# Retiming of the weight-piece splits around phase boundaries, filler matmuls on the tensor engine, reordered last tiles of each mLSTM head, finer output stores

A Trainium2 kernel in raw Bass, reviewed for correctness before it was run.

## The reference

~~~python
import math
import jax, jax.numpy as jnp
from jax import lax
import numpy as np
D_MODEL = 2048
BATCH = 1
SEQ = 256
DEPTH = 1
DEC_BATCH = 8
DEC_SEQ = 4
PAST_LEN = 2048
PAGE_SIZE = 128
D_MIX = D_MODEL
D_MLSTM = D_MIX // 2
N_HEADS = 4
HEAD_DIM = D_MLSTM // N_HEADS
D_CONV = D_MIX - D_MLSTM
CONV_WIDTH = 31
D_FF = 5632
CHUNK = 64
EPS = 1e-6
FFN_RES = 0.5
D_IN = 4 * D_MLSTM + 2 * D_CONV + 2 * N_HEADS
kernel_name = "hymba_mlstm_conformerconv_macaron_step"
def rmsnorm(x, g):
    xf = x.astype(jnp.float32)
    y = xf * lax.rsqrt(jnp.mean(xf * xf, axis=-1, keepdims=True) + EPS)
    return (y * g.astype(jnp.float32)).astype(x.dtype)
def layernorm(x, g, b):
    xf = x.astype(jnp.float32)
    mu = jnp.mean(xf, axis=-1, keepdims=True)
    var = jnp.mean(jnp.square(xf - mu), axis=-1, keepdims=True)
    y = (xf - mu) * lax.rsqrt(var + EPS)
    return (y * g.astype(jnp.float32) + b.astype(jnp.float32)).astype(x.dtype)
def swiglu(x, w_gate, w_up, w_down):
    return (jax.nn.silu(x @ w_gate) * (x @ w_up)) @ w_down
def mlstm_chunkwise(q, k, v, ig, lf, C0, n0, m0):
    B, T, H, Dh = q.shape
    L = math.gcd(T, CHUNK)
    nc = T // L
    def to_chunks(a):
        return jnp.moveaxis(a.reshape((B, nc, L) + a.shape[2:]), 1, 0)
    mask = jnp.tril(jnp.ones((L, L), dtype=bool))
    def step(carry, inp):
        C, n, m = carry
        qc, kc, vc, igc, lfc = inp
        bt = jnp.cumsum(lfc, axis=1).transpose(0, 2, 1)
        it = igc.transpose(0, 2, 1)
        D = bt[..., :, None] - bt[..., None, :] + it[..., None, :]
        D = jnp.where(mask, D, -jnp.inf)
        inter = bt + m[..., None]
        m_t = jnp.maximum(inter, jnp.max(D, axis=-1))
        w_intra = jnp.exp(D - m_t[..., None])
        w_inter = jnp.exp(inter - m_t)
        s = jnp.einsum('blhd,bshd->bhls', qc, kc) * w_intra
        num = (jnp.einsum('bhls,bshd->blhd', s, vc)
               + jnp.einsum('blhd,bhde->blhe', qc, C) * w_inter.transpose(0, 2, 1)[..., None])
        den = jnp.sum(s, axis=-1) + jnp.einsum('blhd,bhd->bhl', qc, n) * w_inter
        denom = jnp.maximum(jnp.abs(den), jnp.exp(-m_t))
        h = num / denom.transpose(0, 2, 1)[..., None]
        m_new = m_t[..., -1]
        g_state = jnp.exp(bt[..., -1] + m - m_new)
        g_keys = jnp.exp(bt[..., -1:] - bt + it - m_new[..., None])
        C_new = g_state[..., None, None] * C + jnp.einsum('bhs,bshd,bshe->bhde', g_keys, kc, vc)
        n_new = g_state[..., None] * n + jnp.einsum('bhs,bshd->bhd', g_keys, kc)
        return (C_new, n_new, m_new), h
    xs = (to_chunks(q), to_chunks(k), to_chunks(v), to_chunks(ig), to_chunks(lf))
    (C, n, m), hs = lax.scan(step, (C0, n0, m0), xs)
    h = jnp.moveaxis(hs, 0, 1).reshape(B, T, H, Dh)
    return h, C, n, m
def conformer_conv(a, b, conv_state, w_dw, b_dw, g_ln, b_ln):
    u = a * jax.nn.sigmoid(b)
    up = jnp.concatenate([conv_state.astype(u.dtype), u], axis=1)
    y = lax.conv_general_dilated(up, w_dw[:, None, :].astype(u.dtype), window_strides=(1,),
                                 padding='VALID', dimension_numbers=('NWC', 'WIO', 'NWC'),
                                 feature_group_count=D_CONV) + b_dw
    y = jax.nn.silu(layernorm(y, g_ln, b_ln))
    return y, up[:, -(CONV_WIDTH - 1):, :]
def layer(x, C0, n0, m0, conv0, p):
    B, T, _ = x.shape
    x = x + FFN_RES * rmsnorm(swiglu(rmsnorm(x, p['g_ffn1_pre']), p['w_ffn1_gate'], p['w_ffn1_up'],
                                     p['w_ffn1_down']), p['g_ffn1_post'])
    h = rmsnorm(x, p['g_mix_pre'])
    proj = h @ p['w_in']
    sizes = [D_MLSTM] * 4 + [D_CONV] * 2 + [N_HEADS] * 2
    cuts = np.cumsum(sizes)[:-1].tolist()
    q, k, v, o, ga, gb, ig, fg = jnp.split(proj, cuts, axis=-1)
    f32 = jnp.float32
    qh = q.astype(f32).reshape(B, T, N_HEADS, HEAD_DIM)
    kh = k.astype(f32).reshape(B, T, N_HEADS, HEAD_DIM) * (HEAD_DIM ** -0.5)
    vh = v.astype(f32).reshape(B, T, N_HEADS, HEAD_DIM)
    i_pre = ig.astype(f32) + p['b_igate'].astype(f32)
    log_f = jax.nn.log_sigmoid(fg.astype(f32) + p['b_fgate'].astype(f32))
    hm, C, n, m = mlstm_chunkwise(qh, kh, vh, i_pre, log_f, C0.astype(f32), n0.astype(f32), m0.astype(f32))
    hm = (jax.nn.sigmoid(o.astype(f32)) * hm.reshape(B, T, D_MLSTM)).astype(x.dtype)
    hc, conv_new = conformer_conv(ga, gb, conv0, p['w_dw'], p['b_dw'], p['g_conv_ln'], p['b_conv_ln'])
    mix = jnp.concatenate([hm, hc.astype(x.dtype)], axis=-1) @ p['w_out']
    x = x + rmsnorm(mix, p['g_mix_post'])
    x = x + FFN_RES * rmsnorm(swiglu(rmsnorm(x, p['g_ffn2_pre']), p['w_ffn2_gate'], p['w_ffn2_up'],
                                     p['w_ffn2_down']), p['g_ffn2_post'])
    return x, C, n, m, conv_new
def setup_inputs(seed: int = 0) -> dict:
    key = jax.random.key(seed)
    ks = iter(jax.random.split(key, 40))
    nrm = lambda shape, s: jax.random.normal(next(ks), shape, jnp.float32) * s
    gain = lambda shape: 1.0 + nrm(shape, 0.05)
    Lr = DEPTH
    b_f = jnp.broadcast_to(jnp.linspace(3.0, 6.0, N_HEADS, dtype=jnp.float32), (Lr, N_HEADS)) + nrm((Lr, N_HEADS), 0.01)
    return {
        "x_prompt": nrm((BATCH, SEQ, D_MODEL), 1.0),
        "x_sample": nrm((DEC_BATCH, DEC_SEQ, D_MODEL), 1.0),
        "state_mlstm_C": nrm((Lr, DEC_BATCH, N_HEADS, HEAD_DIM, HEAD_DIM), 0.1),
        "state_mlstm_n": nrm((Lr, DEC_BATCH, N_HEADS, HEAD_DIM), 0.1),
        "state_mlstm_m": nrm((Lr, DEC_BATCH, N_HEADS), 1.0),
        "state_conv": nrm((Lr, DEC_BATCH, CONV_WIDTH - 1, D_CONV), 0.5),
        "g_ffn1_pre": gain((Lr, D_MODEL)),
        "w_ffn1_gate": nrm((Lr, D_MODEL, D_FF), D_MODEL ** -0.5),
        "w_ffn1_up": nrm((Lr, D_MODEL, D_FF), D_MODEL ** -0.5),
        "w_ffn1_down": nrm((Lr, D_FF, D_MODEL), D_FF ** -0.5),
        "g_ffn1_post": gain((Lr, D_MODEL)),
        "g_mix_pre": gain((Lr, D_MODEL)),
        "w_in": nrm((Lr, D_MODEL, D_IN), D_MODEL ** -0.5),
        "b_igate": nrm((Lr, N_HEADS), 0.1),
        "b_fgate": b_f,
        "w_dw": nrm((Lr, CONV_WIDTH, D_CONV), CONV_WIDTH ** -0.5),
        "b_dw": nrm((Lr, D_CONV), 0.02),
        "g_conv_ln": gain((Lr, D_CONV)),
        "b_conv_ln": nrm((Lr, D_CONV), 0.02),
        "w_out": nrm((Lr, D_MIX, D_MODEL), D_MIX ** -0.5),
        "g_mix_post": gain((Lr, D_MODEL)),
        "g_ffn2_pre": gain((Lr, D_MODEL)),
        "w_ffn2_gate": nrm((Lr, D_MODEL, D_FF), D_MODEL ** -0.5),
        "w_ffn2_up": nrm((Lr, D_MODEL, D_FF), D_MODEL ** -0.5),
        "w_ffn2_down": nrm((Lr, D_FF, D_MODEL), D_FF ** -0.5),
        "g_ffn2_post": gain((Lr, D_MODEL)),
    }
def reference(x_prompt, x_sample, state_mlstm_C, state_mlstm_n, state_mlstm_m, state_conv,
              g_ffn1_pre, w_ffn1_gate, w_ffn1_up, w_ffn1_down, g_ffn1_post,
              g_mix_pre, w_in, b_igate, b_fgate, w_dw, b_dw, g_conv_ln, b_conv_ln, w_out, g_mix_post,
              g_ffn2_pre, w_ffn2_gate, w_ffn2_up, w_ffn2_down, g_ffn2_post):
    sdt = state_mlstm_C.dtype
    Bp = x_prompt.shape[0]
    xp, xs = x_prompt, x_sample
    Cp_l, np_l, mp_l, cp_l = [], [], [], []
    Cs_l, ns_l, ms_l, cs_l = [], [], [], []
    for l in range(DEPTH):
        p = {
            'g_ffn1_pre': g_ffn1_pre[l], 'w_ffn1_gate': w_ffn1_gate[l], 'w_ffn1_up': w_ffn1_up[l],
            'w_ffn1_down': w_ffn1_down[l], 'g_ffn1_post': g_ffn1_post[l],
            'g_mix_pre': g_mix_pre[l], 'w_in': w_in[l], 'b_igate': b_igate[l], 'b_fgate': b_fgate[l],
            'w_dw': w_dw[l], 'b_dw': b_dw[l], 'g_conv_ln': g_conv_ln[l], 'b_conv_ln': b_conv_ln[l],
            'w_out': w_out[l], 'g_mix_post': g_mix_post[l],
            'g_ffn2_pre': g_ffn2_pre[l], 'w_ffn2_gate': w_ffn2_gate[l], 'w_ffn2_up': w_ffn2_up[l],
            'w_ffn2_down': w_ffn2_down[l], 'g_ffn2_post': g_ffn2_post[l],
        }
        C0 = jnp.zeros((Bp, N_HEADS, HEAD_DIM, HEAD_DIM), jnp.float32)
        n0 = jnp.zeros((Bp, N_HEADS, HEAD_DIM), jnp.float32)
        m0 = jnp.zeros((Bp, N_HEADS), jnp.float32)
        conv0 = jnp.zeros((Bp, CONV_WIDTH - 1, D_CONV), xp.dtype)
        xp, Cp, npp, mp, cp = layer(xp, C0, n0, m0, conv0, p)
        xs, Cs, ns, ms, cs = layer(xs, state_mlstm_C[l], state_mlstm_n[l], state_mlstm_m[l], state_conv[l], p)
        Cp_l.append(Cp.astype(sdt)); np_l.append(npp.astype(sdt)); mp_l.append(mp.astype(sdt)); cp_l.append(cp.astype(sdt))
        Cs_l.append(Cs.astype(sdt)); ns_l.append(ns.astype(sdt)); ms_l.append(ms.astype(sdt)); cs_l.append(cs.astype(sdt))
    return (xp, xs,
            jnp.stack(Cp_l), jnp.stack(np_l), jnp.stack(mp_l), jnp.stack(cp_l),
            jnp.stack(Cs_l), jnp.stack(ns_l), jnp.stack(ms_l), jnp.stack(cs_l))
_drawn_inputs = setup_inputs
def setup_inputs(seed=0):
    import zlib
    import numpy as np
    out = dict(_drawn_inputs(seed))
    spreads = {}
    factors = {'b_dw': 3.473, 'b_conv_ln': 7.614, 'g_ffn2_post': 3.455}
    for name, (base, spread) in spreads.items():
        noise = np.random.default_rng([zlib.crc32(name.encode()), seed]).standard_normal(out[name].shape)
        drawn = base * np.exp(spread * noise) if base else spread * noise
        out[name] = __import__('jax').numpy.asarray(drawn.astype(out[name].dtype))
    for name, factor in factors.items():
        out[name] = (out[name] * factor).astype(out[name].dtype)
    return out
~~~

## The kernel before

This version passed the check below.

Parts that the change does not touch are left out, as marked.

~~~python
from contextlib import ExitStack
import concourse.bass as bass
import concourse.mybir as mybir
import numpy as np
F32 = mybir.dt.float32
F32R = mybir.dt.float32r
ALU = mybir.AluOpType
ACT = mybir.ActivationFunctionType
AX_X = mybir.AxisListType.X
P = 128
D_MODEL = 2048
D_FF = 5632
SEQ = 256
NB, NT = 8, 4
NS = NB * NT
TOK = SEQ + NS
H, DH = 4, 256
DC = DH // P
D_MLSTM = H * DH
D_CONV = D_MODEL - D_MLSTM
TAPS = 31
HIST = TAPS - 1
EPS = 1e-6
XC = D_MODEL // P
CC = D_CONV // P
CH = 8
SLOTS = 4
PIECE = CH * P
FF_HALVES = (24, 20)
HEAD_TILES = 12
LOOK = 3
SQ_BUFS = 2
START_SPLITS = {0: 0, 1: 1, 2: 2, 3: 6, 4: 10}
NEXT_SPLITS = {3: 0, 4: 10}
UP_PIECES = [2 * n * XC // CH for n in FF_HALVES]
DOWN_PIECES = [XC * n // CH for n in FF_HALVES]
FFN_PIECES = sum(UP_PIECES) + sum(DOWN_PIECES)
FFN_TILES = sum(2 * n + XC for n in FF_HALVES)
GATE_P, GATE_T = FFN_PIECES, FFN_TILES
HEAD_P, HEAD_T = GATE_P + XC // CH, GATE_T + 1
OUT_P, OUT_T = HEAD_P + H * HEAD_TILES * XC // CH, HEAD_T + H * HEAD_TILES
FFN2_P, FFN2_T = OUT_P + XC * XC // CH, OUT_T + XC
PIECES = FFN2_P + FFN_PIECES
GAINS = ("g_ffn1_pre", "g_ffn1_post", "g_mix_pre", "g_mix_post", "g_ffn2_pre", "g_ffn2_post")
V_TAP = len(GAINS) * XC
V_BDW = V_TAP + CC * TAPS
V_GLN = V_BDW + CC
V_BLN = V_GLN + CC
VEC = V_BLN + CC
R_BM, R_EM, R_GK, R_WI, ROWS = 0, TOK, 2 * TOK, 3 * TOK, 3 * TOK + NS
PADT = 1 + SEQ + NB * (1 + NT)
UP_W = HIST + SEQ + NB * (HIST + NT)
NEW_C = HIST * (1 + NB)
# ... lines 54 to 67 left out
def hybrid_layer_kernel(nc, stream, x_in, vecs, gate_vec, c_in, n_in, conv_in,
                        y_out, cp_out, np_out, cs_out, ns_out, m_out, conv_out):
    with ExitStack() as ctx:
        def sb(name, shape, dt=F32):
            return ctx.enter_context(nc.sbuf_tensor(name, shape, dt))
        def sem(name):
            return ctx.enter_context(nc.semaphore(name))
# ... lines 75 to 109 left out
        C = place("C", [P, NB, DC, DH])
# ... lines 111 to 148 left out
        bank = [ctx.enter_context(nc.psum_tensor(f"bank{i}", [P, 512], F32)) for i in range(8)]
# ... lines 150 to 209 left out
        def _(sp):
            sp.dma_start(vec[:, :], vecs).then_inc(vec_landed, 16)
            for what, n in (("w", 0), ("x", 0), ("w", 1), ("w", 2), ("x", 1), ("w", 3), ("x", 2), ("x", 3)):
                if what == "w":
                    sp.dma_start(raw[:, n, :], stream[n]).then_inc(landed[n], 16)
                else:
                    sp.dma_start(x[:, 4 * n:4 * n + 4, :], x_in[:, 4 * n:4 * n + 4, :]).then_inc(x_landed[n], 16)
            with sp.Fori(1, PIECES // SLOTS) as m:
                for s in range(SLOTS):
                    sp.wait_ge(lo_ready[s % 2], m * 2 + (s // 2 - 1))
                    sp.dma_start(raw[:, s, :], stream[m * SLOTS + s]).then_inc(landed[s], 16)
            for g in range(PIECES // SLOTS * SLOTS, PIECES):
                sp.wait_ge(lo_ready[g % 2], g // 2 - 1)
                sp.dma_start(raw[:, g % SLOTS, :], stream[g]).then_inc(landed[g % SLOTS], 16)
            for c in range(0, XC, 4):
                sp.wait_ge(x_new, 2 * XC + c + 4)
                sp.dma_start(y_out[:, c:c + 4, :], x[:, c:c + 4, :]).then_inc(out_stored, 16)
            sp.wait_ge(out_stored, 16 * (XC // 4))
            sp.wait_ge(stored, 32 + 48 * H)
            sp.wait_ge(small_stored, 32)
        @block.tensor
        def _(pe):
            def tile_start(T, per, i):
                if i is not None or T >= 4:
                    pe.wait_ge(tile_evicted, at(T - 3, per, i))
            def piece_start(g, per, i):
                pe.wait_ge(lo_ready[g % 2], at(g // 2 + 1, per // 2, i))
            def multiply(T, g, j, k, mov_hi, mov_lo, first, last):
                out = bank[T % 4][:, 0:TOK]
                wh = whi[:, g % SLOTS, j * P:(j + 1) * P]
# ... lines 240 to 243 left out
            def project(T, g, tper, gper, i, x_from=None, between=None):
                tile_start(T, tper, i)
                for n in range(XC // CH):
                    piece_start(g + n, gper, i)
                    for j in range(CH):
# ... lines 249 to 252 left out
                        if j == CH - 1:
                            last.then_inc(piece_done, 1)
                        if between is not None:
                            between(k)
            def project_two(T, g, x_from):
                tile_start(T, 0, None)
                tile_start(T + 1, 0, None)
                for n in range(XC // CH):
                    for j in range(CH):
                        k = n * CH + j
                        pe.wait_ge(x_ready, x_from + k + 1)
                        for t in range(2):
                            if j == 0:
                                piece_start(g + 2 * t + n, 0, None)
                            last = multiply(T + t, g + 2 * t + n, j, k, xh, xl, k == 0, k == XC - 1)
                            if t == 0 and n == 0 and j == CH - 1:
                                last.then_inc(piece_done, 1)
                last.then_inc(piece_done, 3)
            def column_sums(out, src):
                pe.matmul(out, ones[:, :], src, start=True, stop=True).then_inc(norm_sum, 1)
            def down(T, g, per_tile, tiles, n_chunks, tper, gper, i, h_from):
                for f in range(tiles * n_chunks):
                    t, k = divmod(f, n_chunks)
                    if k == 0:
                        tile_start(T + t, tper, i)
# ... lines 278 to 281 left out
                    if f % CH == CH - 1:
                        last.then_inc(piece_done, 1)
            def ffn(g, T, h_from, x_from, norm_at):
                for half, n in enumerate(FF_HALVES):
# ... lines 286 to 296 left out
                    T, g = T + 2 * n, g + UP_PIECES[half]
                    tiles = 4 if half == 0 else 8
                    with pe.Fori(0, XC // tiles) as i:
                        down(T, g, 0, tiles, n, tiles, tiles * n // CH, i, h_from)
                    T, g, h_from = T + XC, g + DOWN_PIECES[half], h_from + n
                return g, T
            pe.wait_ge(consts_ready, 1)
            ffn(0, 0, 0, 0, 1)
            pe.wait_ge(ssq_added, SQ_BUFS + XC)
            column_sums(bank[4][:, 0:TOK], ssq[:, :])
            def square_sum(k):
                pe.wait_ge(xsq_ready, XC + k + 1)
                mm = pe.matmul(bank[4][:, 0:TOK], ones[:, :], y[:, k, :], start=(k == 0), stop=(k == XC - 1),
                               skip_group_check=True)
                if k == XC - 1:
                    mm.then_inc(norm_sum, 1)
            pe.wait_ge(norm_var, 2)
            project(GATE_T, GATE_P, 0, 0, None, XC, between=lambda k: k and square_sum(k - 1))
            square_sum(XC - 1)
            def broadcast_rows(h):
                pe.wait_ge(args_ready, 1)
                pe.wait_ge(rows_ready, 4)
                pe.wait_ge(sel_ready, at(1, 1, h))
                pe.wait_ge(tile_evicted, at(HEAD_T + 1, HEAD_TILES, h))
                pe.wait_ge(norm_var, 3)
                half = ROWS // 2
                pe.matmul(bank[5][:, 0:half], sel[:, :], rows[:, 0:half], start=True, stop=True).then_inc(rowsT_done, 1)
                pe.matmul(bank[6][:, 0:half], sel[:, :], rows[:, half:ROWS], start=True, stop=True).then_inc(rowsT_done, 1)
                I4 = ident[0:H, 0:H]
                for t in range(2):
# ... lines 327 to 330 left out
            def to_token_major(h):
                pe.wait_ge(tile_evicted, at(HEAD_T + 8, HEAD_TILES, h))
                for j, src in enumerate((2, 1)):
                    for c in range(DC):
# ... lines 335 to 338 left out
                for b, src in ((5, 2), (6, 1)):
# ... lines 340 to 343 left out
                    mm.then_inc(tr_done, 1)
            def query_memory(h, b):
                if b == 0:
                    pe.wait_ge(c_landed, at(16, 16, h))
# ... lines 348 to 367 left out
            def scores(h):
                pe.wait_ge(col_ready, at(1, 1, h))
                pe.wait_ge(tile_evicted, at(HEAD_T + 10, HEAD_TILES, h))
                k, q = qkvo[:, 1, :, :], qkvo[:, 0, :, :]
                for lo, n, s, m, l in ((0, SEQ, 0, P, 0), (SEQ, P, P, P, P), (SEQ + P, NS, SEQ, NS, SEQ)):
# ... lines 373 to 388 left out
            def attend(h):
                pe.wait_ge(cu_evicted, at(NB + 1, NB + 1, h))
                for e in range(DC):
                    out = bank[5 + e]
                    pe.matmul(out[:, 0:SEQ], vtok[:, 0, e * P:(e + 1) * P], st[:, 0:SEQ], start=True, stop=False,
                              skip_group_check=True)
                    pe.matmul(out[:, P:SEQ], vtok[:, 1, e * P:(e + 1) * P], st[:, SEQ:SEQ + P], start=False,
                              stop=True, skip_group_check=True)
                    pe.matmul(out[:, SEQ:TOK], vs[:, e * P:(e + 1) * P], st[0:NS, SEQ + P:SEQ + P + NS],
                              start=False, stop=False, skip_group_check=True)
                    pe.matmul(out[:, SEQ:TOK], qct[:, e * P:(e + 1) * P], ident[0:NS, 0:NS],
                              start=False, stop=True, skip_group_check=True).then_inc(num_done, 1)
            with pe.Fori(0, H) as h:
                def in_first_o(k):
                    if k == CH - 1:
                        scores(h)
                    elif k >= CH:
                        query_memory(h, k - CH)
                def in_second_o(k):
                    if k <= NB:
                        update_memory(h, k)
                    elif k == NB + 3:
                        denominators(h)
                for q in range(HEAD_TILES):
                    project(HEAD_T + q, HEAD_P + 2 * q, HEAD_TILES, 2 * HEAD_TILES, h,
                            between=in_first_o if q == 10 else in_second_o if q == 11 else None)
                    if q == 4:
                        broadcast_rows(h)
# ... lines 417 to 420 left out
            def out_half(T, g, q, lo, i, conv_from=None):
                piece_start(g, 8, i)
                for j in range(CH):
# ... lines 424 to 427 left out
                    else:
                        last = multiply(T, g, j, j, mh, ml, j == 0, False)
                last.then_inc(piece_done, 1)
            def multiply_conv(T, g, j):
                out = bank[T % 4][:, 0:TOK]
# ... lines 433 to 438 left out
            pe.wait_ge(st_ready, H)
            pe.matmul(bank[4][:, 0:TOK], ones[:, :], ysum, start=True, stop=True).then_inc(ln_sum, 1)
            pe.wait_ge(mix_ready, 2 * H)
            for q in range(4):
                tile_start(OUT_T + q, 0, None)
                out_half(OUT_T + q, OUT_P + q, q, False, None)
                if q == 0:
                    pe.wait_ge(hm_num, 2 * H)
                    for c in range(CC):
                        pe.wait_ge(ln_sq, c + 1)
                        mm = pe.matmul(bank[5][:, 0:TOK], ones[:, :], sq8[:, c, :], start=(c == 0), stop=(c == CC - 1))
                    mm.then_inc(ln_sqsum, 1)
            for q in range(4):
                out_half(OUT_T + q, OUT_P + 4 + q, q, True, None, 0 if q == 0 else None)
            with pe.Fori(1, XC // 4) as i:
                for q in range(4):
                    tile_start(OUT_T + q, 4, i)
                    out_half(OUT_T + q, OUT_P + q, q, False, i)
                for q in range(4):
                    out_half(OUT_T + q, OUT_P + 4 + q, q, True, i)
            pe.wait_ge(ssq_added, SQ_BUFS + 2 * XC)
            column_sums(bank[4][:, 0:TOK], ssq[:, :])
            ffn(FFN2_P, FFN2_T, sum(FF_HALVES), 2 * XC, 2)
            pe.wait_ge(ssq_added, SQ_BUFS + 3 * XC)
            column_sums(bank[4][:, 0:TOK], ssq[:, :])
        @block.scalar
        def _(act):
            def split_hi(g, per=0, i=None):
                if g >= PIECES:
                    return
                act.wait_ge(landed[g % SLOTS], at(16 * (g // SLOTS + 1), 16 * per // SLOTS, i))
                if g >= SLOTS or i is not None:
                    act.wait_ge(piece_done, at(g - 3, per, i))
                act.activation(whi[:, g % SLOTS, :], raw[:, g % SLOTS, :], ACT.Copy).then_inc(hi_ready, 1)
            def norm_root(k, scale):
# ... lines 474 to 476 left out
            def x_operands(g, pre, n_new, splits):
                for c in range(XC):
# ... lines 479 to 483 left out
                    else:
                        act.wait_ge(x_new, n_new + c + 1)
                    act.activation(xh[:, c, :], x[:, c, :], ACT.Copy, scale=gain(pre, c)).then_inc(x_hi, 1)
                    if n_new is not None or c % 2:
                        act.activation(y[:, c, :], x[:, c, :], ACT.Square).then_inc(xsq_ready, 1)
            def ffn(g, T, f_from, sq_from, norm_at):
                for half, n in enumerate(FF_HALVES):
                    def body(i, first):
                        for jj in range(2):
                            f = f_from + jj
                            if not first:
                                split_hi(g + 4 * jj + 3, 8, i)
                            if not first or jj:
                                split_hi(g + 4 * jj + 4, 8, i)
                            else:
                                for p in range(5, 8):
                                    split_hi(g + p)
                                norm_root(norm_at, 1.0)
                            act.wait_ge(tile_evicted, at(T + 2 * jj + 1, 4, i))
                            if i is not None or f >= 1:
                                act.wait_ge(gated, at(f, 2, i))
                            act.activation(scr[:, 2, :], scr[:, jj, :], ACT.Sigmoid).then_inc(sig_ready, 1)
                            if not first or jj:
                                split_hi(g + 4 * jj + 5, 8, i)
                                split_hi(g + 4 * jj + 6, 8, i)
                            act.wait_ge(h_f32, at(f + 1, 2, i))
                            act.activation(hh[:, jj if i is None else i * 2 + jj, :], scr[:, 4, :], ACT.Copy)\
                               .then_inc(h_hi, 1)
                    if half == 0:
                        body(None, True)
                    with act.Fori(1 - half, n // 2) as i:
                        body(i, False)
# ... lines 516 to 534 left out
                            act.activation(sq[:, (sq_from + t) % 2, :], y[:, at(d0 + t, tiles, i), :],
                                           ACT.Square).then_inc(sq_ready, 1)
                        t += 1
            act.wait_ge(vec_landed, 16)
            x_operands(0, "g_ffn1_pre", None, START_SPLITS)
            ffn(0, 0, 0, 0, 0)
            norm_root(1, 4.0)
            x_operands(GATE_P, "g_mix_pre", 0, NEXT_SPLITS)
            norm_root(2, 1.0)
            act.wait_ge(az_ready, 1)
            act.activation(scr[0:H, 3, :], scr[0:H, 2, :], ACT.Exp, scale=-1.0).then_inc(e_ready, 1)
            split_hi(HEAD_P + 3)
            act.wait_ge(e1_ready, 1)
            act.activation(scr[0:H, 4, :], scr[0:H, 3, :], ACT.Ln).then_inc(ln_ready, 1)
            act.wait_ge(args_ready, 1)
            for k in range(2):
                act.activation(compact(rows[:, R_EM:R_EM + TOK], k), padded(mrun, k), ACT.Exp, scale=-1.0)\
                   .then_inc(rows_ready, 1)
            act.activation(rows[:, R_GK:R_GK + TOK], scr[0:H, 6, :], ACT.Exp).then_inc(rows_ready, 1)
            act.activation(rows[:, R_WI:ROWS], scr[0:H, 0, 0:NS], ACT.Exp).then_inc(rows_ready, 1)
            act.wait_ge(m_ready, 1)
            act.dma_start(m_out[:, 0:NT], mout[:, 0:NT]).then_inc(stored, 16)
            act.dma_start(m_out[:, NT:1 + NB], mout[:, NT:1 + NB]).then_inc(stored, 16)
            with act.Fori(0, H) as h:
                for q in range(HEAD_TILES):
                    split_hi(HEAD_P + 2 * q + 4, 2 * HEAD_TILES, h)
                    if q == 0:
                        act.wait_ge(hi_ready, at(HEAD_P + 5, 2 * HEAD_TILES, h))
                        act.dma_start(hist[:, :, :], conv_in[h]).then_inc(hist_landed, 16)
                    if q in (1, 3):
                        act.wait_ge(tile_evicted, at(HEAD_T + q + 1, HEAD_TILES, h))
                        act.activation(scr[:, 2, :], scr[:, 1, :], ACT.Sigmoid).then_inc(sigb_ready, 1)
                    if q == 1:
# ... lines 568 to 613 left out
                    if q in (10, 11):
                        o = q - 10
                        act.wait_ge(tile_evicted, at(HEAD_T + q + 1, HEAD_TILES, h))
                        act.activation(qkvo[:, 3, o, :], scr[:, o, :], ACT.Sigmoid).then_inc(osig_ready, 1)
                    if q == 10:
                        act.wait_ge(qc_done, at(1, 1, h))
                        act.activation(qct[:, :], bank[7][0:NS, 0:DH], ACT.Copy).then_inc(qc_evicted, 1)
                    if q == 11:
                        for e in range(DC):
                            act.wait_ge(hm_ready, at(e + 1, 2, h))
                            act.activation(mh[:, h * DC + e, :], scr[:, 4 + e, :], ACT.Copy).then_inc(hm_hi, 1)
                        act.wait_ge(cu_evicted, at(NB + 1, NB + 1, h))
                        act.dma_start(cs_out[h], C[:, :, :, :]).then_inc(stored, 16)
                        act.dma_start(cp_out[h], cpr[:, :, :]).then_inc(stored, 16)
                    split_hi(HEAD_P + 2 * q + 5, 2 * HEAD_TILES, h)
            for c in range(CC):
                act.wait_ge(ln_cent, c + 1)
                act.activation(sq8[:, c, :], yc[:, c, :], ACT.Square).then_inc(ln_sq, 1)
            act.wait_ge(ln_var, 1)
            act.activation(scr[:, 6, :], scr[:, 5, :], ACT.Sqrt).then_inc(ln_sd, 1)
            act.wait_ge(stored, 32 + 48 * H)
            for c in range(CC):
                if c == 4:
                    split_hi(OUT_P + 4)
                act.wait_ge(ln_yn, c + 1)
                act.activation(sg8[:, c, :], yc[:, c, :], ACT.Sigmoid, scale=vec[:, V_GLN + c:V_GLN + c + 1],
                               bias=vec[:, V_BLN + c:V_BLN + c + 1]).then_inc(ln_sig, 1)
            for c in range(CC):
                act.wait_ge(ln_silu, c + 1)
                act.activation(xh[:, c, :], yc[:, c, :], ACT.Copy).then_inc(ln_hi, 1)
            for p in range(5, 7):
                split_hi(OUT_P + p)
            def out_body(i, i0):
                for p in range(8):
# ... lines 648 to 652 left out
                        n = XC + t + 4 * i0
                        act.wait_ge(ssq_added, at(SQ_BUFS + n - 1, 4, i))
                        act.activation(sq[:, n % 2, :], y[:, at(t + 4 * i0, 4, i), :], ACT.Square).then_inc(sq_ready, 1)
            out_body(None, 0)
            with act.Fori(1, XC // 4) as i:
                out_body(i, 0)
            norm_root(3, 1.0)
            x_operands(FFN2_P, "g_ffn2_pre", XC, NEXT_SPLITS)
            ffn(FFN2_P, FFN2_T, sum(FF_HALVES), 2 * XC, 4)
            norm_root(5, 4.0)
        @block.vector
        def _(dve):
            chain = Chain(dve, dve_chain)
            link = chain.link
            def split_lo(g, per=0, i=None):
                if g % 2 or g >= PIECES:
                    return
                dve.wait_ge(hi_ready, at(g + 1, per, i))
# ... lines 671 to 693 left out
            def residual(g, post, pre, n_x, n_new):
                for c in range(XC + 1):
# ... lines 696 to 698 left out
                    if c < XC:
                        dve.wait_ge(t_ready, n_new + c + 1)
                        dve.scalar_tensor_tensor(out=x[:, c, :], in0=scr[:, c % 4, :], scalar=gain(post, c),
                                                 in1=x[:, c, :], op0=ALU.mult, op1=ALU.add).then_inc(x_new, 1)
                    if c:
                        x_lo(pre, c - 1, n_x)
            def last_residual(post, n_new):
# ... lines 706 to 708 left out
                for c in range(XC):
                    if c + 1 in mine:
                        if c + 1 > mine[0]:
                            dve.wait_ge(x_new, n_new + c - 1)
                        link(dve.tensor_tensor(scr[:, 4, :], y[:, c + 1, :], rpost[:, :], ALU.mult))
                    if c not in mine:
# ... lines 715 to 717 left out
                    dve.scalar_tensor_tensor(out=x[:, c, :], in0=t, scalar=gain(post, c),
                                             in1=x[:, c, :], op0=ALU.mult, op1=ALU.add).then_inc(x_new, 1)
            def square_tree(k, g):
                dve.wait_ge(xsq_ready, k)
                n = XC // 2
                while n:
# ... lines 724 to 730 left out
                    n //= 2
            def evict_scaled(T, tper, i, out, k=None):
                src = bank[T % 4][:, 0:TOK]
                if k is None:
# ... lines 735 to 739 left out
                dve.wait_ge(tile_evicted, at(T + 1, tper, i))
            def ffn(g, T, f_from, norm_at):
                for half, n in enumerate(FF_HALVES):
                    def body(i, first):
                        for jj in range(2):
                            f = f_from + jj
                            if not first or jj:
                                split_lo(g + 4 * jj + 4, 8, i)
                            dve.wait_ge(piece_done, at(g + 4 * jj + 2, 8, i))
                            if first and jj == 0:
                                norm_factor(norm_at, rstd)
                            evict_scaled(T + 2 * jj, 4, i, scr[:, jj, :])
                            if not first or jj:
                                split_lo(g + 4 * jj + 6, 8, i)
                            dve.wait_ge(piece_done, at(g + 4 * jj + 4, 8, i))
                            evict_scaled(T + 2 * jj + 1, 4, i, scr[:, 3, :])
                            dve.wait_ge(gated, at(f + 1, 2, i))
                            dve.tensor_tensor(scr[:, 4, :], scr[:, 5 + jj, :], scr[:, 3, :], ALU.mult).then_inc(h_f32, 1)
# ... lines 758 to 777 left out
            def down_body(g, T, tiles, n, per, i, half, d0):
                t = 0
                for p in range(per):
                    split_lo(g + p + LOOK, per, i)
                    if (p + 1) * CH >= (t + 1) * n:
                        dve.wait_ge(piece_done, at(g + p + 1, per, i))
                        out = y[:, at(d0 + t, tiles, i), :]
                        src = bank[(T + t) % 4][:, 0:TOK]
# ... lines 786 to 797 left out
            norm_factor(2, rstd)
            dve.wait_ge(piece_done, GATE_P + 2)
            g_in, g_f, g_az, g_e, g_ln, g_lf, g_arg = (scr[0:H, k, :] for k in range(7))
            gates = bank[GATE_T % 4]
# ... lines 802 to 835 left out
            dve.tensor_copy(mout[:, 1:1 + NB].rearrange("h (b t) -> h b t", t=1),
                            padded(mrun, 1)[:, :, NT - 1:NT]).then_inc(m_ready, 1)
            def conv_taps(j, a, b):
                acc_p = scr[:, 3, 0:SEQ]
                acc_d = scr[:, 3, SEQ:TOK].rearrange("p (b t) -> p b t", b=NB)
# ... lines 841 to 850 left out
                    link(ins)
            HEAD_LINKS = 67
            with dve.Fori(0, H) as h:
                chain.enter(h, HEAD_LINKS)
                k_, v_ = qkvo[:, 1, :, :], qkvo[:, 2, :, :]
                for q in range(HEAD_TILES):
                    split_lo(HEAD_P + 2 * q + 4, 2 * HEAD_TILES, h)
                    if q < 11:
                        dve.wait_ge(piece_done, at(HEAD_P + 2 * q + 2, 2 * HEAD_TILES, h))
                    T = HEAD_T + q
                    if q == 0:
                        evict_scaled(T, HEAD_TILES, h, scr[:, 0, :])
                        dve.tensor_copy(wcur[:, :, :].rearrange("p c t -> p (c t)"),
                                        vec[:, bass.ds(h * (2 * TAPS) + V_TAP, 2 * TAPS)])
                        dve.tensor_copy(bcur[:, :], vec[:, bass.ds(h * 2 + V_BDW, 2)])
                        dve.tensor_scalar(sel[:, :], ones[0:H, :], ident[0:H, bass.ds(h, 1)], None,
                                          ALU.mult).then_inc(sel_ready, 1)
                        dve.wait_ge(sel_ready, at(1, 1, h))
# ... lines 869 to 877 left out
                    elif q in (4, 5):
# ... lines 879 to 890 left out
                        else:
                            dve.tensor_copy(yc[:, h * 2, :], scr[:, 3, :]).then_inc(conv_done, 1)
                            dve.wait_ge(conv_done, at(1, 2, h))
                    elif q in (6, 7):
                        evict_scaled(T, HEAD_TILES, h, v_[:, q - 6, :])
                        dve.wait_ge(u_ready, at(2, 2, h))
                        conv_taps(1, 8 * (q - 6), 8 * (q - 5))
                    elif q in (8, 9):
# ... lines 899 to 901 left out
                        else:
# ... lines 903 to 909 left out
                                last = dve.tensor_tensor(
                                    qwn[:, c, :].rearrange("p (b t) -> p b t", b=NB),
                                    qw[c],
                                    n0[:, bass.ds(h, 1), c, :].rearrange("p o b -> p b o").broadcast_to([P, NB, NT]),
                                    ALU.mult)
                            last.then_inc(qw_ready, 1)
                            conv_taps(1, 20, 26)
                    elif q == 10:
                        evict_scaled(T, HEAD_TILES, h, scr[:, 0, :])
                        dve.wait_ge(sc_done, at(1, 1, h))
                        dve.wait_ge(w_ready, at(1, 1, h))
                        n = SEQ + P
                        dve.tensor_tensor(st[:, 0:n], bank[4][:, 0:n], wt[:, 0:n], ALU.mult)
                        dve.tensor_tensor(st[0:NS, n:n + NS], bank[4][0:NS, n:n + NS], wt[0:NS, n:n + NS],
                                          ALU.mult).then_inc(st_ready, 1)
                        for b in range(NB + 1):
                            dve.wait_ge(cu_done, at(b + 1, NB + 1, h))
                            src = bank[5 + b % 2][:, :]
                            if b < NB:
                                Cb = C[:, b, :, :].rearrange("p c e -> p (c e)")
                                g_st = bc[:, R_WI + b * NT + NT - 1:R_WI + (b + 1) * NT]
                                dve.scalar_tensor_tensor(out=Cb, in0=Cb, scalar=g_st, in1=src, op0=ALU.mult,
                                                         op1=ALU.add).then_inc(cu_evicted, 1)
                            else:
                                dve.wait_ge(stored, at(48, 48, h))
                                dve.tensor_copy(cpr[:, :, :].rearrange("p c e -> p (c e)"), src)\
                                   .then_inc(cu_evicted, 1)
                        conv_taps(1, 26, TAPS)
                        dve.tensor_copy(yc[:, h * 2 + 1, :], scr[:, 3, :]).then_inc(conv_done, 1)
                        dve.wait_ge(conv_done, at(2, 2, h))
                        dve.wait_ge(kg_ready, at(1, 1, h))
                        dve.tensor_reduce(nnp[:, bass.ds(h, 1), :].rearrange("p o c -> p (o c)"),
                                          scr[:, 5:7, 0:SEQ], AX_X, ALU.add)
                        link(dve.tensor_reduce(nred[:, :, :].rearrange("p c b -> p (c b)"),
                                               scr[:, 5:7, SEQ:TOK].rearrange("p c (b t) -> p c b t", b=NB), AX_X,
                                               ALU.add))
# ... lines 946 to 955 left out
                    else:
                        dve.wait_ge(den_ready, at(1, 1, h))
                        link(dve.tensor_tensor(scr[:, 2, :], scr[:, 2, :], bc[:, R_EM:R_EM + TOK], ALU.max))
                        link(dve.reciprocal(scr[:, 2, :], scr[:, 2, :]))
                        dve.wait_ge(piece_done, at(HEAD_P + 2 * q + 2, 2 * HEAD_TILES, h))
                        evict_scaled(T, HEAD_TILES, h, scr[:, 1, :])
                        for e in range(DC):
# ... lines 963 to 972 left out
            for c in range(CC):
                dve.tensor_tensor(yc[:, c, :], yc[:, c, :], scr[:, 0, :], ALU.subtract).then_inc(ln_cent, 1)
            dve.wait_ge(ln_sqsum, 1)
            dve.tensor_scalar(scr[:, 5, :], bank[5][:, 0:TOK], 1.0 / D_CONV, EPS, ALU.mult, ALU.add)\
# ... lines 977 to 979 left out
            for c in range(CC):
                dve.tensor_tensor(yc[:, c, :], yc[:, c, :], scr[:, 1, :], ALU.mult).then_inc(ln_yn, 1)
                dve.wait_ge(ln_yn, c + 1)
                dve.tensor_scalar(sq8[:, c, :], yc[:, c, :], vec[:, V_GLN + c:V_GLN + c + 1],
# ... lines 984 to 990 left out
            def out_body(i):
                for p in range(8):
                    if i is not None or p >= 4:
                        split_lo(OUT_P + p + LOOK, 8, i)
                    if p >= 4:
                        t = p - 4
                        dve.wait_ge(piece_done, at(OUT_P + p + 1, 8, i))
                        dve.tensor_copy(y[:, at(t, 4, i), :], bank[(OUT_T + t) % 4][:, 0:TOK]).then_inc(tile_evicted, 1)
            dve.wait_ge(stored, 32 + 48 * H)
# ... lines 1000 to 1010 left out
        def _(pool):
            def split_lo(g, per=0, i=None):
                if g % 2 == 0 or g >= PIECES:
                    return
# ... lines 1015 to 1026 left out
            def times_rpost(n_new, c):
                if n_new + c >= 4:
                    pool.wait_ge(x_new, n_new + c - 3)
                pool.tensor_tensor(scr[:, c % 4, :], y[:, c, :], rpost[:, :], ALU.mult).then_inc(t_ready, 1)
            def residual(k, n_new):
# ... lines 1032 to 1034 left out
            def ffn(g, T, f_from, sq_from, k):
                for half, n in enumerate(FF_HALVES):
                    def body(i, first):
                        for jj in range(2):
                            f = f_from + jj
                            if not first:
                                split_lo(g + 4 * jj + 3, 8, i)
                            elif jj == 0:
                                split_lo(g + 5)
                                split_lo(g + 7)
                            pool.wait_ge(sig_ready, at(f + 1, 2, i))
                            pool.tensor_tensor(scr[:, 5 + jj, :], scr[:, jj, :], scr[:, 2, :], ALU.mult).then_inc(gated, 1)
                            if not first or jj:
                                split_lo(g + 4 * jj + 5, 8, i)
                    if half == 0:
                        body(None, True)
                    with pool.Fori(1 - half, n // 2) as i:
                        body(i, False)
                    T, g = T + 2 * n, g + UP_PIECES[half]
                    tiles = 4 if half == 0 else 8
                    per = tiles * n // CH
                    loops = XC // tiles
# ... lines 1057 to 1071 left out
            pool.memset(ident[:, :], 0.0).then_inc(pool_chain, 1)
            pool.memset(ones[:, :], 1.0).then_inc(ssq_added, SQ_BUFS)
            pool.wait_ge(pool_chain, 1)
            pool.affine_select(out=ident[:, :], in_=ident[:, :], compare_op=ALU.not_equal, fill=1.0, base=0,
# ... lines 1076 to 1101 left out
            pool.affine_select(out=mask[:, :], in_=mask[:, :], compare_op=ALU.is_ge, fill=0.0, base=NT - 1,
                               pattern=[[NT, NB]], channel_multiplier=-1).then_inc(pads_ready, 1)
            pool.wait_ge(x_new, XC)
            pool.memset(ysum, 0.0)
            for q in qm:
# ... lines 1107 to 1109 left out
            with pool.Fori(0, H) as h:
                for q in range(HEAD_TILES):
# ... lines 1112 to 1120 left out
                    if q == 6:
                        pool.wait_ge(w_exp, at(1, 1, h))
                        pool.wait_ge(tile_evicted, at(HEAD_T + 6, HEAD_TILES, h))
                        pool.wait_ge(bc_ready, at(2, 2, h))
                        pool.tensor_tensor(scr[:, 5, :], qkvo[:, 1, 0, :], bc[:, R_GK:R_GK + TOK], ALU.mult)
# ... lines 1126 to 1136 left out
                    if q in (6, 11):
                        j = 0 if q == 6 else 1
                        pool.wait_ge(conv_done, at(j + 1, 2, h))
                        pool.tensor_tensor(ysum, ysum, yc[:, h * 2 + j, :], ALU.add).then_inc(ysum_added, 1)
                        pool.wait_ge(ysum_added, at(j + 1, 2, h))
                    if q == 11:
# ... lines 1143 to 1151 left out
            for c in range(CC):
                pool.wait_ge(ln_sig, c + 1)
                pool.wait_ge(ln_z, c + 1)
                pool.tensor_tensor(yc[:, c, :], sq8[:, c, :], sg8[:, c, :], ALU.mult).then_inc(ln_silu, 1)
            split_lo(OUT_P + 5)
            def out_body(i):
# ... lines 1158 to 1188 left out
def kernel(**inputs):
# ... lines 1190 to 1229 left out
    args = {k: nc.dram_tensor(k, v.shape, F32, kind="ExternalInput").ap() for k, v in arrays.items()}
    args |= {k: nc.dram_tensor(k, s, F32, kind="ExternalOutput").ap() for k, s in outs.items()}
# ... lines 1232 to 1245 left out
~~~

## The change

The change aims to shorten idle stretches without altering any arithmetic. Weight pieces are split into their high and low parts earlier at the FFN, gate, head and output boundaries, so the tensor engine finds its next piece ready. Short runs of `ones` by `ones` matmuls keep that engine's clock up while it would wait for norms. Within a head, the convolution finishes in tile 9, the score product is taken before tile 10 is evicted, and the final store is cut so the last DMA is smaller.

~~~diff
--- before.py
+++ after.py
@@ -30,9 +30,9 @@
 HEAD_TILES = 12
 LOOK = 3
 SQ_BUFS = 2
 START_SPLITS = {0: 0, 1: 1, 2: 2, 3: 6, 4: 10}
-NEXT_SPLITS = {3: 0, 4: 10}
+NEXT_SPLITS = {4: 14}
 UP_PIECES = [2 * n * XC // CH for n in FF_HALVES]
 DOWN_PIECES = [XC * n // CH for n in FF_HALVES]
 FFN_PIECES = sum(UP_PIECES) + sum(DOWN_PIECES)
 FFN_TILES = sum(2 * n + XC for n in FF_HALVES)
@@ -220,12 +220,13 @@
                     sp.dma_start(raw[:, s, :], stream[m * SLOTS + s]).then_inc(landed[s], 16)
             for g in range(PIECES // SLOTS * SLOTS, PIECES):
                 sp.wait_ge(lo_ready[g % 2], g // 2 - 1)
                 sp.dma_start(raw[:, g % SLOTS, :], stream[g]).then_inc(landed[g % SLOTS], 16)
-            for c in range(0, XC, 4):
-                sp.wait_ge(x_new, 2 * XC + c + 4)
-                sp.dma_start(y_out[:, c:c + 4, :], x[:, c:c + 4, :]).then_inc(out_stored, 16)
-            sp.wait_ge(out_stored, 16 * (XC // 4))
+            groups = ((0, 4), (4, 8), (8, 12), (12, 14), (14, 16))
+            for a, b in groups:
+                sp.wait_ge(x_new, 2 * XC + b)
+                sp.dma_start(y_out[:, a:b, :], x[:, a:b, :]).then_inc(out_stored, 16)
+            sp.wait_ge(out_stored, 16 * len(groups))
             sp.wait_ge(stored, 32 + 48 * H)
             sp.wait_ge(small_stored, 32)
         @block.tensor
         def _(pe):
@@ -267,8 +268,11 @@
                             last = multiply(T + t, g + 2 * t + n, j, k, xh, xl, k == 0, k == XC - 1)
                             if t == 0 and n == 0 and j == CH - 1:
                                 last.then_inc(piece_done, 1)
                 last.then_inc(piece_done, 3)
+            def keep_warm(n):
+                for _ in range(n):
+                    pe.matmul(bank[5][:, 0:P], ones[:, :], ones[:, :], start=True, stop=True)
             def column_sums(out, src):
                 pe.matmul(out, ones[:, :], src, start=True, stop=True).then_inc(norm_sum, 1)
             def down(T, g, per_tile, tiles, n_chunks, tper, gper, i, h_from):
                 for f in range(tiles * n_chunks):
@@ -300,11 +304,14 @@
                         down(T, g, 0, tiles, n, tiles, tiles * n // CH, i, h_from)
                     T, g, h_from = T + XC, g + DOWN_PIECES[half], h_from + n
                 return g, T
             pe.wait_ge(consts_ready, 1)
+            keep_warm(16)
             ffn(0, 0, 0, 0, 1)
+            keep_warm(8)
             pe.wait_ge(ssq_added, SQ_BUFS + XC)
             column_sums(bank[4][:, 0:TOK], ssq[:, :])
+            keep_warm(20)
             def square_sum(k):
                 pe.wait_ge(xsq_ready, XC + k + 1)
                 mm = pe.matmul(bank[4][:, 0:TOK], ones[:, :], y[:, k, :], start=(k == 0), stop=(k == XC - 1),
                                skip_group_check=True)
@@ -399,12 +406,14 @@
                     pe.matmul(out[:, SEQ:TOK], qct[:, e * P:(e + 1) * P], ident[0:NS, 0:NS],
                               start=False, stop=True, skip_group_check=True).then_inc(num_done, 1)
             with pe.Fori(0, H) as h:
                 def in_first_o(k):
-                    if k == CH - 1:
+                    if k == CH:
                         scores(h)
-                    elif k >= CH:
-                        query_memory(h, k - CH)
+                    elif k > CH:
+                        query_memory(h, k - CH - 1)
+                    if k == XC - 1:
+                        query_memory(h, NB - 1)
                 def in_second_o(k):
                     if k <= NB:
                         update_memory(h, k)
                     elif k == NB + 3:
@@ -455,10 +464,12 @@
                     tile_start(OUT_T + q, 4, i)
                     out_half(OUT_T + q, OUT_P + q, q, False, i)
                 for q in range(4):
                     out_half(OUT_T + q, OUT_P + 4 + q, q, True, i)
+            keep_warm(8)
             pe.wait_ge(ssq_added, SQ_BUFS + 2 * XC)
             column_sums(bank[4][:, 0:TOK], ssq[:, :])
+            keep_warm(20)
             ffn(FFN2_P, FFN2_T, sum(FF_HALVES), 2 * XC, 2)
             pe.wait_ge(ssq_added, SQ_BUFS + 3 * XC)
             column_sums(bank[4][:, 0:TOK], ssq[:, :])
         @block.scalar
@@ -492,20 +503,22 @@
                         for jj in range(2):
                             f = f_from + jj
                             if not first:
                                 split_hi(g + 4 * jj + 3, 8, i)
-                            if not first or jj:
                                 split_hi(g + 4 * jj + 4, 8, i)
-                            else:
-                                for p in range(5, 8):
+                            elif jj == 0:
+                                for p in range(5, 9):
                                     split_hi(g + p)
                                 norm_root(norm_at, 1.0)
+                            else:
+                                split_hi(g + 9)
                             act.wait_ge(tile_evicted, at(T + 2 * jj + 1, 4, i))
                             if i is not None or f >= 1:
                                 act.wait_ge(gated, at(f, 2, i))
                             act.activation(scr[:, 2, :], scr[:, jj, :], ACT.Sigmoid).then_inc(sig_ready, 1)
+                            if not first:
+                                split_hi(g + 4 * jj + 5, 8, i)
                             if not first or jj:
-                                split_hi(g + 4 * jj + 5, 8, i)
                                 split_hi(g + 4 * jj + 6, 8, i)
                             act.wait_ge(h_f32, at(f + 1, 2, i))
                             act.activation(hh[:, jj if i is None else i * 2 + jj, :], scr[:, 4, :], ACT.Copy)\
                                .then_inc(h_hi, 1)
@@ -537,8 +550,9 @@
                         t += 1
             act.wait_ge(vec_landed, 16)
             x_operands(0, "g_ffn1_pre", None, START_SPLITS)
             ffn(0, 0, 0, 0, 0)
+            split_hi(GATE_P + 3)
             norm_root(1, 4.0)
             x_operands(GATE_P, "g_mix_pre", 0, NEXT_SPLITS)
             norm_root(2, 1.0)
             act.wait_ge(az_ready, 1)
@@ -551,14 +565,14 @@
                 act.activation(compact(rows[:, R_EM:R_EM + TOK], k), padded(mrun, k), ACT.Exp, scale=-1.0)\
                    .then_inc(rows_ready, 1)
             act.activation(rows[:, R_GK:R_GK + TOK], scr[0:H, 6, :], ACT.Exp).then_inc(rows_ready, 1)
             act.activation(rows[:, R_WI:ROWS], scr[0:H, 0, 0:NS], ACT.Exp).then_inc(rows_ready, 1)
+            split_hi(HEAD_P + 4)
             act.wait_ge(m_ready, 1)
             act.dma_start(m_out[:, 0:NT], mout[:, 0:NT]).then_inc(stored, 16)
             act.dma_start(m_out[:, NT:1 + NB], mout[:, NT:1 + NB]).then_inc(stored, 16)
             with act.Fori(0, H) as h:
                 for q in range(HEAD_TILES):
-                    split_hi(HEAD_P + 2 * q + 4, 2 * HEAD_TILES, h)
                     if q == 0:
                         act.wait_ge(hi_ready, at(HEAD_P + 5, 2 * HEAD_TILES, h))
                         act.dma_start(hist[:, :, :], conv_in[h]).then_inc(hist_landed, 16)
                     if q in (1, 3):
@@ -625,17 +639,16 @@
                         act.wait_ge(cu_evicted, at(NB + 1, NB + 1, h))
                         act.dma_start(cs_out[h], C[:, :, :, :]).then_inc(stored, 16)
                         act.dma_start(cp_out[h], cpr[:, :, :]).then_inc(stored, 16)
                     split_hi(HEAD_P + 2 * q + 5, 2 * HEAD_TILES, h)
+                    split_hi(HEAD_P + 2 * q + 6, 2 * HEAD_TILES, h)
             for c in range(CC):
                 act.wait_ge(ln_cent, c + 1)
                 act.activation(sq8[:, c, :], yc[:, c, :], ACT.Square).then_inc(ln_sq, 1)
             act.wait_ge(ln_var, 1)
             act.activation(scr[:, 6, :], scr[:, 5, :], ACT.Sqrt).then_inc(ln_sd, 1)
             act.wait_ge(stored, 32 + 48 * H)
             for c in range(CC):
-                if c == 4:
-                    split_hi(OUT_P + 4)
                 act.wait_ge(ln_yn, c + 1)
                 act.activation(sg8[:, c, :], yc[:, c, :], ACT.Sigmoid, scale=vec[:, V_GLN + c:V_GLN + c + 1],
                                bias=vec[:, V_BLN + c:V_BLN + c + 1]).then_inc(ln_sig, 1)
             for c in range(CC):
@@ -655,8 +668,9 @@
                         act.activation(sq[:, n % 2, :], y[:, at(t + 4 * i0, 4, i), :], ACT.Square).then_inc(sq_ready, 1)
             out_body(None, 0)
             with act.Fori(1, XC // 4) as i:
                 out_body(i, 0)
+            split_hi(FFN2_P + 3)
             norm_root(3, 1.0)
             x_operands(FFN2_P, "g_ffn2_pre", XC, NEXT_SPLITS)
             ffn(FFN2_P, FFN2_T, sum(FF_HALVES), 2 * XC, 4)
             norm_root(5, 4.0)
@@ -742,10 +756,12 @@
                 for half, n in enumerate(FF_HALVES):
                     def body(i, first):
                         for jj in range(2):
                             f = f_from + jj
-                            if not first or jj:
+                            if not first:
                                 split_lo(g + 4 * jj + 4, 8, i)
+                            elif jj == 0:
+                                split_lo(g + 8)
                             dve.wait_ge(piece_done, at(g + 4 * jj + 2, 8, i))
                             if first and jj == 0:
                                 norm_factor(norm_at, rstd)
                             evict_scaled(T + 2 * jj, 4, i, scr[:, jj, :])
@@ -853,10 +869,11 @@
             with dve.Fori(0, H) as h:
                 chain.enter(h, HEAD_LINKS)
                 k_, v_ = qkvo[:, 1, :, :], qkvo[:, 2, :, :]
                 for q in range(HEAD_TILES):
-                    split_lo(HEAD_P + 2 * q + 4, 2 * HEAD_TILES, h)
                     if q < 11:
+                        split_lo(HEAD_P + 2 * q + 4, 2 * HEAD_TILES, h)
+                    if q < 10:
                         dve.wait_ge(piece_done, at(HEAD_P + 2 * q + 2, 2 * HEAD_TILES, h))
                     T = HEAD_T + q
                     if q == 0:
                         evict_scaled(T, HEAD_TILES, h, scr[:, 0, :])
@@ -912,17 +929,20 @@
                                     qw[c],
                                     n0[:, bass.ds(h, 1), c, :].rearrange("p o b -> p b o").broadcast_to([P, NB, NT]),
                                     ALU.mult)
                             last.then_inc(qw_ready, 1)
-                            conv_taps(1, 20, 26)
+                            conv_taps(1, 20, TAPS)
+                            dve.tensor_copy(yc[:, h * 2 + 1, :], scr[:, 3, :]).then_inc(conv_done, 1)
+                            dve.wait_ge(conv_done, at(2, 2, h))
                     elif q == 10:
-                        evict_scaled(T, HEAD_TILES, h, scr[:, 0, :])
                         dve.wait_ge(sc_done, at(1, 1, h))
                         dve.wait_ge(w_ready, at(1, 1, h))
                         n = SEQ + P
                         dve.tensor_tensor(st[:, 0:n], bank[4][:, 0:n], wt[:, 0:n], ALU.mult)
                         dve.tensor_tensor(st[0:NS, n:n + NS], bank[4][0:NS, n:n + NS], wt[0:NS, n:n + NS],
                                           ALU.mult).then_inc(st_ready, 1)
+                        dve.wait_ge(piece_done, at(HEAD_P + 2 * q + 2, 2 * HEAD_TILES, h))
+                        evict_scaled(T, HEAD_TILES, h, scr[:, 0, :])
                         for b in range(NB + 1):
                             dve.wait_ge(cu_done, at(b + 1, NB + 1, h))
                             src = bank[5 + b % 2][:, :]
                             if b < NB:
@@ -933,11 +953,9 @@
                             else:
                                 dve.wait_ge(stored, at(48, 48, h))
                                 dve.tensor_copy(cpr[:, :, :].rearrange("p c e -> p (c e)"), src)\
                                    .then_inc(cu_evicted, 1)
-                        conv_taps(1, 26, TAPS)
-                        dve.tensor_copy(yc[:, h * 2 + 1, :], scr[:, 3, :]).then_inc(conv_done, 1)
-                        dve.wait_ge(conv_done, at(2, 2, h))
+                        split_lo(HEAD_P + 2 * q + 6, 2 * HEAD_TILES, h)
                         dve.wait_ge(kg_ready, at(1, 1, h))
                         dve.tensor_reduce(nnp[:, bass.ds(h, 1), :].rearrange("p o c -> p (o c)"),
                                           scr[:, 5:7, 0:SEQ], AX_X, ALU.add)
                         link(dve.tensor_reduce(nred[:, :, :].rearrange("p c b -> p (c b)"),
@@ -1041,11 +1059,13 @@
                                 split_lo(g + 4 * jj + 3, 8, i)
                             elif jj == 0:
                                 split_lo(g + 5)
                                 split_lo(g + 7)
+                            else:
+                                split_lo(g + 9)
                             pool.wait_ge(sig_ready, at(f + 1, 2, i))
                             pool.tensor_tensor(scr[:, 5 + jj, :], scr[:, jj, :], scr[:, 2, :], ALU.mult).then_inc(gated, 1)
-                            if not first or jj:
+                            if not first:
                                 split_lo(g + 4 * jj + 5, 8, i)
                     if half == 0:
                         body(None, True)
                     with pool.Fori(1 - half, n // 2) as i:
~~~

## The check

The check is the build for the chip, then a run in the instruction-level simulator with its race detector on. The run must end, and the outputs must be finite and agree with the reference within bounds. The ways it can end:

A. it passes
B. a data race: two accesses to the same memory (SBUF, PSUM or DRAM) that nothing orders, a PSUM bank conflict among them
C. a semaphore race: a wait that different increments can meet, or an increment or clear that is not ordered with a wait and can change what the wait sees
D. deadlock or hang: instructions wait on each other for ever, whether the build finds the cycle, the simulator stops, or the run times out
E. NaN or inf turns up in an output or on the way
F. wrong values: finite, but they differ from the reference by more than the check allows
G. a read of memory that was never written or still holds another tile's data, or an access out of bounds
H. the build refuses the kernel: no space, an operand or instruction that the hardware rules do not allow, or a check of the builder such as low-precision accumulation
I. the chip stops the program with an error

## The review, before the run

Constants used: GATE_P=264, HEAD_P=266, OUT_P=362, FFN2_P=394. Splitting piece g needs `piece_done >= g-3`, so PE must have finished piece g-4.

**ACT split order.** `hi_ready` is a plain count, so pieces must be split in order.
- Gate: +3 now precedes `norm_root(1, 4.0)`, +4 comes at c=14, then HEAD_P+3 and HEAD_P+4.
- The head loop then does 2q+5 and 2q+6. At h=3, q=11 that ends at HEAD_P+100 = OUT_P+4, exactly the split removed from the layernorm.
- FFN first body: 5..8, 9, 10, then 11 from the loop. Nothing is skipped or doubled.

**DVE and Pool lows.** DVE keeps 2q+4 for q<11, and 26 moves into q==10 as `2 * q + 6`. In the FFN it does 8 then 10, with 6 presumably in `square_tree`. Pool does 5, 7, 9, then 11.

**Possible cycles.**
- FFN first body: DVE waits for hi(g+8) before `norm_factor`, and ACT waits for PE piece g+4. That piece needs `project_two` and lo(g+4), both earlier. It does not need tile T evicted, since T+2 uses another bank. The PE `norm_at` values 1 and 2 fit a tree count, not `norm_var`.
- HEAD_P+4 before `m_ready`: it needs PE piece HEAD_P, which comes before `broadcast_rows`.
- OUT_P+4 before the layernorm: it needs PE piece OUT_P. PE issues that before `pe.wait_ge(ln_sq, c + 1)`, and `hm_hi` precedes the split.
- DVE lo(HEAD_P+26) after the memory updates: hi(26) needs piece 22, finished at k=7 of tile 11. DVE has by then seen update 8, and ACT q==10 needs only the tile 10 eviction and `qc_done`.
- Tile 10: `scores` at k=8 now also needs lo(HEAD_P+21), whose high part is made at the end of ACT q==8, independent of scores. DVE waits `sc_done` before evicting tile 10, and scores needs only tile 9 evicted.

**Query order.** k=9..15 gives b=0..6, and k=15 adds b=7. That is eight calls in the old order.

**Convolution.** Taps 20..30 run in q==9. The 62 tap links per head are unchanged, so `HEAD_LINKS` = 67 still fits. `conv_done` only comes earlier. The `yc` copy follows the last link.

**Filler matmuls on bank 5.**
- The `ones` memset precedes the Pool work that should raise `consts_ready`.
- Around FFN1, bank 5 has no reader yet.
- After the output projection, its last reader is the DVE variance read. That read precedes the evictions which later `tile_start` calls wait on.
- Every filler has start and stop set, and no group is open in bank 5. The Trainium skill's PSUM page says a starting matmul clears written bits only within its own bank, so bank 4 sums are untouched.

**Buffers in flight.** The earlier `whi` and `wlo` writes keep the `piece_done` guard. A `raw` slot is reloaded only after its low split. `scr[:, 0, :]` is written later than before, and `st` is written after this head's `sc_done`, hence after the previous head's PE reads.

**Stores.** Thresholds are 32+4, 8, 12, 14 and 16. Five DMAs give 80 = `16 * len(groups)`.

**Numerics and shapes.** Operands and accumulation order of real outputs are unchanged.

**Least trusted.** The DVE `residual` lines that split g+4 are not shown. If they used a fixed chunk 10, DVE would wait for a high part that ACT makes only at c=14, after `x_new` has reached 14, and both would stop. The `g` argument and the three-line gap fit a loop over `NEXT_SPLITS`; then DVE at c=14 has already produced the 14 chunks ACT needs. The producer of `w_ready` is also hidden, but Pool's `w_exp` wait at q==6 places it well before tile 10.

Chances: A 0.79, B 0.05, C 0.02, D 0.09, E 0.01, F 0.02, G 0.01, H 0.01, I 0.00.

Forecast: A.

## The result

The version passed the check.

## Which parts matter

Each of these was run through the same check:

- the change without its part at lines 304 to 461 (from `ffn(0, 0, 0, 0, 1)`) of the kernel before: passed the check
- the change without its part at lines 916 to 1047 (from `conv_taps(1, 20, 26)`) of the kernel before: failed with a data race ("PsumBankConflict: PSUM bank conflict (core 0): DVE READ(bank3) and the earlier PE WRITE(bank3) both use PSUM bank 3, partitions 0-31, and nothing orders them: the earlier instruction is PE instruction #6996 and engine DVE is only synchronized with PE instructions through #6970. Two engines may not access one 2048-byte PSUM bank within the same 32-partition quadrant at the same time, reads included and whether or not their bytes overlap (here partitions 0-127 on PE and 0-127 on DVE): the bank is one single-ported RAM per partition and the hardware does no")

## Why

The version passed, and the two runs with a part left out show which part the result leans on.

**Tile 10 of each head.** The change takes tile 10's wait out of the common code (`if q < 10:`) and puts it lower, in `q == 10`. There `dve.wait_ge(piece_done, at(HEAD_P + 2 * q + 2, 2 * HEAD_TILES, h))` now stands just before `evict_scaled(T, HEAD_TILES, h, scr[:, 0, :])`. Tile 10 uses pieces HEAD_P+20 and HEAD_P+21, so the count HEAD_P+22 means that PE has finished the tile.

The run without the part from `conv_taps(1, 20, 26)` keeps the narrowed `q < 10` and loses the new wait, and it failed with a PSUM bank conflict on bank 3. The numbers agree. GATE_T is 120, HEAD_T is 121, and (121 + 10) % 4 is 3 on every head, because HEAD_TILES is a multiple of 4. Tiles 2 and 6 of a head use bank 3 too, but they keep their waits, and tile 11 has its own in the `else` branch. The message does not name the tile or the head; the code does the matching. In that run nothing later in the branch could help, since `sc_done` came after the eviction.

The same left-out part also holds `split_lo(HEAD_P + 2 * q + 6, ...)`. Without it, `if q < 11:` leaves DVE's low split of HEAD_P+26 undone. That run stopped at the race first, so what this would do is not run.

**Order inside tile 10.** PE calls `scores(h)` at k=8, and `scores` asks for `tile_evicted` at HEAD_T+10, meaning tiles up to 9. DVE evicts tile 9 in its `q` 9 branch, then splits HEAD_P+24, and only then waits for `sc_done`. That split needs the high part of HEAD_P+24, which needs PE to have finished HEAD_P+20 at k=7, ahead of the scores. So neither the eviction of tile 9 nor that split stands behind DVE's wait on the scores. Queries 0 to 6 run at k=9 to 15, and query 7 is added at k=15: eight in the old order.

**Split of HEAD_P+26.** Its high part needs piece HEAD_P+22, done at k=7 of tile 11. DVE asks for it after the loop over `cu_done`, whose last update PE issues at k=8. Asking before that loop would put DVE's evictions behind PE progress made between the updates, which could stall; not run.

**Counts of high splits.** `hi_ready` is one count, so pieces must come in order. The gate phase gives GATE_P+3, GATE_P+4, HEAD_P+3 and HEAD_P+4. Each head tile then gives 2q+5 and 2q+6, and the last head ends at OUT_P+4, exactly the split removed from the layernorm. In the first FFN body the order is 5 to 8, 9, 10, and the loop begins at 11. A skipped or swapped piece would make the count vouch for the wrong one; not run.

**Filler matmuls.** `keep_warm` writes columns 0 to 127 of bank 5 with start and stop set, while the printed sums that raise `norm_sum` use bank 4; the layernorm's square sum does use bank 5, between the two groups of filler calls. The run without the calls, and with the old scores and query placement, also passed. So that part is not needed for correctness, and its presence does no harm either.

**Stores.** Five groups give 80 = `16 * len(groups)`, and DVE raises `x_new` in chunk order.

Not settled: the early FFN and gate splits were never removed alone, and several helpers (`residual`, `norm_factor`, PE's FFN head, Pool's head loop) are only partly printed. There the pass is the evidence.

## On a chip

The pass does not show that the `ones` by `ones` matmuls keep the array at its fast clock or save time: the Trainium skill's page "TensorE: Matmul & The Clock Gate" ties that clock to a free-running activity window, whose phase differs from run to run. No chip run is shown.

## The review in hindsight

The forecast was right. What carried it was accounting: following the high splits piece by piece to "OUT_P+4, exactly the split removed from the layernorm", and walking the waits of tiles 10 and 11 in program order. The place it trusted least, the split inside `residual`, caused no failure.

There is one real gap. Under tile 10 the review says "DVE waits `sc_done` before evicting tile 10", but it never takes up the `piece_done` wait that `if q < 10:` removes and the `q == 10` branch restores. `sc_done` comes from k=8 and does not cover the matmuls up to k=15, so it is not what orders the read of bank 3. The run with that part left out, matched to the code, shows that the result depends on the restored wait. Comparing the narrowed condition with the added line, and working out (121 + 10) % 4, would have named this as the sharpest edge.

## What to carry to other kernels

When a loop's common wait is narrowed to fewer trips, find for each excluded trip the wait that replaces it, and check that it stands before the first access it must guard. A nearby wait on another event of the same engine is no substitute if that event comes earlier than the last write. Edits that are spread out can be one unit: here the narrowed condition without its replacement wait was a PSUM bank conflict. Where splits move across phase borders under one counting semaphore, list the sequence through the whole program and look for gaps and repeats.
